# A change to a kernel

A Trainium2 kernel in raw Bass for eight cores. Each change is traced through the code before it is run; then its result is given, and at the end why.

## The reference

~~~python
import jax, jax.numpy as jnp
from jax import lax
import numpy as np
D_MODEL = 1024
BATCH = 8
SEQ = 4096
DEPTH = 1
CHUNK = 64
SUB = 16
N_SUB = CHUNK // SUB
HG_DK = 128
HG_HEADS = D_MODEL // HG_DK
HG_DV = D_MODEL // HG_HEADS
HG_WIDTH = HG_HEADS * HG_DK
HG_VWIDTH = HG_HEADS * HG_DV
CONV_WIDTH = D_MODEL
CONV_TAPS = 31
FFN_HIDDEN = -(-8 * D_MODEL // (3 * 256)) * 256
DEEPNORM_ALPHA = (2 * DEPTH) ** 0.25
DEEPNORM_BETA = (8 * DEPTH) ** -0.25
LN_EPS = 1e-5
IN_WIDTH = 2 * HG_WIDTH + 2 * HG_VWIDTH + 2 * CONV_WIDTH + 2 * D_MODEL
IN_SPLITS = [HG_WIDTH,
             2 * HG_WIDTH,
             2 * HG_WIDTH + HG_VWIDTH,
             2 * HG_WIDTH + 2 * HG_VWIDTH,
             2 * HG_WIDTH + 2 * HG_VWIDTH + CONV_WIDTH,
             2 * HG_WIDTH + 2 * HG_VWIDTH + 2 * CONV_WIDTH,
             2 * HG_WIDTH + 2 * HG_VWIDTH + 2 * CONV_WIDTH + D_MODEL]
kernel_name = "hgrn2_conformer_conv_gated_hybrid"
def layer_norm(x, g, b):
    xf = x.astype(jnp.float32)
    mu = jnp.mean(xf, axis=-1, keepdims=True)
    var = jnp.mean(jnp.square(xf - mu), axis=-1, keepdims=True)
    y = (xf - mu) * lax.rsqrt(var + LN_EPS) * g.astype(jnp.float32) + b.astype(jnp.float32)
    return y.astype(x.dtype)
def rms_norm(x, g):
    xf = x.astype(jnp.float32)
    y = xf * lax.rsqrt(jnp.mean(jnp.square(xf), axis=-1, keepdims=True) + LN_EPS)
    return y * g.astype(jnp.float32)
def _hgrn2_chunk_step(state, inp):
    q, k, v, g = inp
    bsz, h = q.shape[0], q.shape[1]
    b = jnp.cumsum(g, axis=2)
    o = jnp.einsum('bhck,bhkv->bhcv', q * jnp.exp(b), state)
    qs = q.reshape(bsz, h, N_SUB, SUB, HG_DK)
    ks = k.reshape(bsz, h, N_SUB, SUB, HG_DK)
    vs = v.reshape(bsz, h, N_SUB, SUB, HG_DV)
    bs = b.reshape(bsz, h, N_SUB, SUB, HG_DK)
    tri = jnp.tril(jnp.ones((SUB, SUB), dtype=bool))
    diff = bs[:, :, :, :, None, :] - bs[:, :, :, None, :, :]
    decay = jnp.exp(jnp.where(tri[:, :, None], diff, -jnp.inf))
    a_diag = jnp.einsum('bhntk,bhnsk,bhntsk->bhnts', qs, ks, decay)
    o_diag = jnp.einsum('bhnts,bhnsv->bhntv', a_diag, vs)
    ref = jnp.concatenate([jnp.zeros_like(bs[:, :, :1, -1]), bs[:, :, :-1, -1]], axis=2)
    q_x = qs * jnp.exp(bs - ref[:, :, :, None, :])
    earlier = jnp.arange(CHUNK)[None, :] < (jnp.arange(N_SUB) * SUB)[:, None]
    k_exp = ref[:, :, :, None, :] - b[:, :, None, :, :]
    k_x = k[:, :, None] * jnp.exp(jnp.where(earlier[:, :, None], k_exp, -jnp.inf))
    a_cross = jnp.einsum('bhntk,bhnsk->bhnts', q_x, k_x)
    o_cross = jnp.einsum('bhnts,bhsv->bhntv', a_cross, v)
    o = o + (o_diag + o_cross).reshape(bsz, h, CHUNK, HG_DV)
    b_end = b[:, :, -1]
    k_end = k * jnp.exp(b_end[:, :, None, :] - b)
    state = jnp.exp(b_end)[..., None] * state + jnp.einsum('bhck,bhcv->bhkv', k_end, v)
    return state, o
def hgrn2_recurrence(q, k, v, g):
    bsz, seq = q.shape[0], q.shape[1]
    n = seq // CHUNK
    def to_chunks(t):
        return t.reshape(bsz, n, CHUNK, HG_HEADS, t.shape[-1]).transpose(1, 0, 3, 2, 4)
    state0 = jnp.zeros((bsz, HG_HEADS, HG_DK, HG_DV), jnp.float32)
    _, o = lax.scan(_hgrn2_chunk_step, state0, (to_chunks(q), to_chunks(k), to_chunks(v), to_chunks(g)))
    return o.transpose(1, 0, 3, 2, 4).reshape(bsz, seq, HG_HEADS, HG_DV)
def causal_depthwise_conv(u, w, bias):
    y = lax.conv_general_dilated(u, w[:, None, :].astype(u.dtype), window_strides=(1,),
                                 padding=[(CONV_TAPS - 1, 0)],
                                 dimension_numbers=('NWC', 'WIO', 'NWC'),
                                 feature_group_count=u.shape[-1])
    return y + bias.astype(u.dtype)
def setup_inputs(seed: int = 0) -> dict:
    key = jax.random.key(seed)
    ks = jax.random.split(key, 20)
    f32 = jnp.float32
    def nrm(k, shape, scale):
        return jax.random.normal(k, shape, f32) * scale
    return {
        "x": jax.random.normal(ks[0], (BATCH, SEQ, D_MODEL), f32),
        "w_in": nrm(ks[1], (DEPTH, D_MODEL, IN_WIDTH), D_MODEL ** -0.5),
        "lb_param": nrm(ks[2], (DEPTH + 1, HG_WIDTH), 0.1),
        "hg_norm_g": 1.0 + nrm(ks[3], (DEPTH, HG_DV), 0.01),
        "w_hg_out": nrm(ks[4], (DEPTH, HG_VWIDTH, D_MODEL), HG_VWIDTH ** -0.5),
        "conv_w": nrm(ks[5], (DEPTH, CONV_TAPS, CONV_WIDTH), CONV_TAPS ** -0.5),
        "conv_b": nrm(ks[6], (DEPTH, CONV_WIDTH), 0.01),
        "conv_ln_g": 1.0 + nrm(ks[7], (DEPTH, CONV_WIDTH), 0.01),
        "conv_ln_b": nrm(ks[8], (DEPTH, CONV_WIDTH), 0.01),
        "w_conv_out": nrm(ks[9], (DEPTH, CONV_WIDTH, D_MODEL), CONV_WIDTH ** -0.5),
        "w_out": nrm(ks[10], (DEPTH, D_MODEL, D_MODEL), D_MODEL ** -0.5 * DEEPNORM_BETA),
        "ln1_g": 1.0 + nrm(ks[11], (DEPTH, D_MODEL), 0.01),
        "ln1_b": nrm(ks[12], (DEPTH, D_MODEL), 0.01),
        "w_ffn_in": nrm(ks[13], (DEPTH, D_MODEL, 2 * FFN_HIDDEN), D_MODEL ** -0.5),
        "w_ffn_out": nrm(ks[14], (DEPTH, FFN_HIDDEN, D_MODEL), FFN_HIDDEN ** -0.5 * DEEPNORM_BETA),
        "ln2_g": 1.0 + nrm(ks[15], (DEPTH, D_MODEL), 0.01),
        "ln2_b": nrm(ks[16], (DEPTH, D_MODEL), 0.01),
    }
def reference(x, w_in, lb_param, hg_norm_g, w_hg_out, conv_w, conv_b, conv_ln_g, conv_ln_b,
              w_conv_out, w_out, ln1_g, ln1_b, w_ffn_in, w_ffn_out, ln2_g, ln2_b):
    dtype = x.dtype
    bsz, seq = x.shape[0], x.shape[1]
    lb_all = jnp.cumsum(jax.nn.softmax(lb_param.astype(jnp.float32), axis=0), axis=0)
    h = x
    for l in range(DEPTH):
        proj = h @ w_in[l]
        q_in, f_logit, i_in, o_gate, glu_v, glu_g, gate_a, gate_b = jnp.split(proj, IN_SPLITS, axis=-1)
        lb = lb_all[l]
        f = lb + (1.0 - lb) * jax.nn.sigmoid(f_logit.astype(jnp.float32))
        k = (1.0 - f).reshape(bsz, seq, HG_HEADS, HG_DK)
        g = jnp.log(f).reshape(bsz, seq, HG_HEADS, HG_DK)
        q = (jax.nn.silu(q_in.astype(jnp.float32)) * HG_DK ** -0.5).reshape(bsz, seq, HG_HEADS, HG_DK)
        v = i_in.astype(jnp.float32).reshape(bsz, seq, HG_HEADS, HG_DV)
        o = hgrn2_recurrence(q, k, v, g)
        o = rms_norm(o, hg_norm_g[l]).reshape(bsz, seq, HG_VWIDTH)
        o = (o * jax.nn.silu(o_gate.astype(jnp.float32))).astype(dtype)
        y_a = o @ w_hg_out[l]
        u = glu_v * jax.nn.sigmoid(glu_g)
        u = causal_depthwise_conv(u, conv_w[l], conv_b[l])
        u = jax.nn.silu(layer_norm(u, conv_ln_g[l], conv_ln_b[l]))
        y_b = u @ w_conv_out[l]
        mixed = jax.nn.sigmoid(gate_a) * y_a + jax.nn.sigmoid(gate_b) * y_b
        h = layer_norm(DEEPNORM_ALPHA * h + mixed @ w_out[l], ln1_g[l], ln1_b[l])
        gu = h @ w_ffn_in[l]
        ffn_g, ffn_u = jnp.split(gu, [FFN_HIDDEN], axis=-1)
        ffn = (jax.nn.silu(ffn_g) * ffn_u) @ w_ffn_out[l]
        h = layer_norm(DEEPNORM_ALPHA * h + ffn, ln2_g[l], ln2_b[l])
    return h
~~~

## The kernel

This version passes the check below. Parts that the changes do not touch are left out, as marked.

~~~python
import numpy as np
from contextlib import ExitStack
import concourse.bass as bass
import concourse.mybir as mybir
from concourse.bass_utils import run_bass_kernel_spmd
F32 = mybir.dt.float32
BF16 = mybir.dt.bfloat16
AF = mybir.ActivationFunctionType
ALU = mybir.AluOpType
D = 1024
NH = 8
FFN = 2816
# ... lines 13 to 19 left out
TS = 512
NST = SEQ // TS
NBLK = SEQ // 128
NSTEP = 4 * NST
TW = 158
CG = 16
# ... lines 26 to 31 left out
PP_N = 52
# ... lines 33 to 96 left out
def build_nc(S):
# ... lines 98 to 117 left out
    A = Sbuf(nc)
    es = ExitStack()
    with es:
# ... lines 121 to 126 left out
        pp = A.at("pp", take(PP_N * 4), [128, PP_N], F32)
        identB = A.at("identB", take(256), [128, 128], BF16)
        ones128 = A.at("ones128", take(256), [128, 128], BF16)
        ones1024 = A.at("ones1024", take(256), [128, 128], BF16)
# ... lines 131 to 137 left out
        cb = pp[:, 20:28]
# ... lines 139 to 190 left out
        hT = inR("hT", [128, 8, TS], BF16)
        part = A.at("part", ro + 8192, [128, 8, TS], F32)
        on0 = A.at("on0", ro + 24576, [128, 8, TS], BF16)
        cpre = inU("cpre", [128, 8, TS], F32)
        mixed = A.at("mixed", wo + 3 * 8192, [128, 8, TS], BF16)
        un = inU("un", [128, 8, TS], BF16)
        on2 = inU("on2", [128, 8, TS], BF16)
        scb = [inT(f"b{i}", [128, TS], BF16) for i in range(2)]
        cmean = inT("cmean", [128, TS], F32)
        crstd = inT("crstd", [128, TS], F32)
        sc = [inT(f"q{i}", [128, TS], F32) for i in range(4)]
# ... lines 202 to 209 left out
        def sem(name):
            return es.enter_context(nc.semaphore(name))
        pe_f, pe_q, pe_t, pe_a, pe_k, pe_og, pe_o, pe_v, pe_m = [sem("pe_" + n) for n in "f q t a k og o v m".split()]
        pe_glu, pe_conv = sem("pe_glu"), sem("pe_conv")
        pe_mg, pe_op, pe_f1, pe_f2, pe_ls = [sem("pe_" + n) for n in "mg op f1 f2 ls".split()]
        x0_cast, glu_tanh, y_act = sem("x0_cast"), sem("glu_tanh"), sem("y_act")
        f_tanh, q_silu, o_silu, o_sq, f_ln = [sem(n) for n in "f_tanh q_silu o_silu o_sq f_ln".split()]
        v_copy, ek_exp, en_exp, r_ln, r_exp, lb_tanh = [sem(n) for n in "v_copy ek_exp en_exp r_ln r_exp lb_tanh".split()]
        gate, f1_silu, hb_done, ln2_id = [sem(n) for n in "gate f1_silu hb_done ln2_id".split()]
        cv_sq, cv_mean, cv_lv, cv_rstd, un_done = [sem(n) for n in "cv_sq cv_mean cv_lv cv_rstd un_done".split()]
        ones_set, w8_cast, w0_cast, w1_cast, xt_cast = [sem(n) for n in "ones_set w8_cast w0_cast w1_cast xt_cast".split()]
        prep, mask_done, glu_u, y_dve = [sem(n) for n in "prep mask_done glu_u y_dve".split()]
        kt_copy, am_done, u_up, ot_done, f_scan = [sem(n) for n in "kt_copy am_done u_up ot_done f_scan".split()]
        qp_done, k3_done, ke_done, q2_done, on_done = [sem(n) for n in "qp_done k3_done ke_done q2_done on_done".split()]
# ... lines 224 to 230 stand in the diff
        d_v = {i: sem(f"d_v{i}") for i in (0, 1, 2, 4, 5, 6)}
        d_vp = {i: sem(f"d_vp{i}") for i in (0, 1, 2, 4, 5, 6)}
        d_vs = {i: sem(f"d_vs{i}") for i in (0, 1, 2, 4, 5, 6)}
        d_T = [sem(f"d_T{i}") for i in range(2)]
        d_w1 = [sem(f"d_w1_{i}") for i in range(5)]
        d_x = {t: sem(f"d_x{t}") for t in range(3, NST)}
        d_y = [sem(f"d_y{i}") for i in range(3)]
        d_os, d_on, d_xT2, d_pp, d_id, d_tab, d_lnt = [sem("d_" + n) for n in "os on xT2 pp id tab lnt".split()]
        d_cast = {g: sem(f"d_cast{g}") for g in (0, 9, 25)}
        d_cp = [sem(f"d_cp{q}") for q in range(4)]
        d_R = [sem(f"d_R{i}") for i in range(2)]
        d_out = [sem(f"d_out{i}") for i in range(2)]
        d_ht = [sem(f"d_ht{i}") for i in range(4)]
        d_stage = list(d_v.values()) + list(d_vs.values()) + d_T + d_ht + d_R
        loads = []
        def plan_loads():
            seq = [0, 4] * 4 + [0, 4, 2, 1] * 2 + [5, 6, 2, 1, 0, 4] * 64
            plain, cast, seen = {}, {}, set()
            def add(b, used, kc=8):
# ... lines 250 to 300 left out
        def one(i):
            return pst[:, i * 512:(i + 1) * 512]
# ... lines 303 to 312 left out
        def tensor_program(pe):
            def products(lst):
                for o, l, r, s0, s1 in lst:
                    i = pe.matmul(o, lhsT=l, rhs=r, start=s0, stop=s1)
                return i
# ... lines 318 to 434 left out
            def outputs(s):
# ... lines 436 to 445 left out
                products(lst).then_inc(pe_o, 1)
# ... lines 447 to 450 left out
            def merge_half(n, ps, py):
# ... lines 452 to 454 left out
                W, src = slots[o["slot"]], (xT2, on2, un) if i else (xT[:, 0], on0, un)
# ... lines 456 to 488 left out
            def merge_67(n):
                if n == 0:
                    pe.wait_ge(*y_copied(4 * CG - 1))
                    pe.wait_ge(*y_copied(4 * CG - 2))
                elif n == 3:
                    pe.wait_ge(cv_mean, 1)
                    pe.wait_ge(cv_var, 1)
# ... lines 496 to 498 left out
                merge_half(n, one(6), one(7))
            def merge_23(n):
                if n == 9:
                    pe.wait_ge(v_copy, NSTEP)
                else:
# ... lines 504 to 509 stand in the diff
            for s in range(1, NSTEP):
                p, t = divmod(s, NST)
# ... lines 512 to 523 left out
                run_units(s, AT_Q)
                half_at(s, AT_Q)
                keys(s)
# ... lines 527 to 538 stand in the diff
                    pe.wait_ge(kt_copy, 1)
                if t == 0:
# ... lines 541 to 550 left out
            keys(NSTEP)
            merge_67(10)
            state_terms(NSTEP)
            merge_23(11)
            outputs(NSTEP)
            ring = [6, 7, 2, 3, 0, 1, 4, 5]
            read_by = {6: (gate, 11), 7: (branch, 11), 2: (gate, 12), 3: (branch, 12),
                       0: (ot_done, NSTEP), 1: (ot_done, NSTEP), 4: (r_ln, NSTEP), 5: (r_ln, NSTEP)}
            taken = [0]
            def bank(done, value):
                b = ring[taken[0] % 8]
                taken[0] += 1
                pe.wait_ge(*read_by[b])
                read_by[b] = (done, value)
                return one(b)
            def merge_ring(n):
                merge_half(n, bank(gate, n + 1), bank(branch, n + 1))
# ... lines 568 to 585 stand in the diff
                        o = loads[op_load[i] + nb]
                        pe.wait_ge(*o["here"])
                        if tb == 0 and nb == 0:
                            pe.wait_ge(mix, 8 * (i + 1))
                        ps = bank(op_res, 8 * i + 2 * tb + nb + 1)
                        products([(ps, mixed[:, kc, tb * 128:(tb + 1) * 128], slots[o["slot"]][:, kc, :], kc == 0, kc == 7)
                                  for kc in range(8)]).then_inc(pe_op, 1)
            def ffn_in(i):
                for tb in range(4):
                    pe.wait_ge(d_ht[tb], OFF + 16 * (i + 1))
                for jj in range(NFF):
# ... lines 597 to 599 left out
                    pg, pu = bank(f1_silu, NFF * i + jj + 1), bank(f1_act, NFF * i + jj + 1)
                    for ps, c in ((pg, jc), (pu, 256 + jc)):
# ... lines 602 to 611 stand in the diff
                    for g in range(3):
                        pe.wait_ge(f1_act, NFF * i + min(8 * g + 8, NFF))
                        o = loads[f2_load[i, nb] + g]
                        pe.wait_ge(*o["here"])
                        inst = products([(ps, actb[:, kc, tb * 128:(tb + 1) * 128], slots[o["slot"]][:, kc % 8, :],
# ... lines 617 to 619 left out
            for n in range(16, 32):
                merge_ring(n)
# ... lines 622 to 635 left out
        def scalar_program(act):
# ... lines 637 to 643 left out
            def run_units(s, at):
                for n in behind[s][at]:
# ... lines 646 to 653 left out
                    elif units[n][1] % 2:
                        G = units[n][1]
                        act.wait_ge(pe_conv, G + 1)
# ... lines 657 to 723 left out
            def conv_square(i, j, out):
                act.wait_ge(d_cp[j // 2], 16 * (i + 1))
                ac(out, cpre[:, j, :], AF.Square, bias=cb[:, j:j + 1]).then_inc(cv_sq, 1)
# ... lines 727 to 735 left out
            def conv_mean(i, ps):
                ac(cmean[:], ps, AF.Copy).then_inc(cv_mean, 1)
            def half_at(s, at):
                if (s, at) in HALF_AT:
                    merge_gate(HALF_AT[s, at], one(6))
                for j in SHIFT_AT.get((s, at), ()):
                    if j == 0:
                        act.wait_ge(pe_v, 24)
# ... lines 744 to 762 left out
            for s in range(2, NSTEP):
# ... lines 764 to 771 left out
                if s == 29:
                    act.wait_ge(pe_ls, 1)
# ... lines 774 to 786 left out
            merge_gate(8, one(6))
            merge_gate(9, one(2))
            merge_gate(10, one(6))
            merge_gate(11, one(2))
            out_square(NSTEP)
            ring = [6, 7, 2, 3, 0, 1, 4, 5]
            taken = [0]
            def bank():
                taken[0] += 1
                return one(ring[(taken[0] - 1) % 8])
            def merge_ring(n):
                ps = bank()
                bank()
                merge_gate(n, ps)
# ... lines 801 to 823 stand in the diff
                conv_silu(1, j)
            def hidden_copy(i, tb):
# ... lines 826 to 833 left out
            def silu_f1(i, jj, ps):
# ... lines 835 to 839 left out
                ac(sc[jj % 2][:], ps, AF.Silu).then_inc(f1_silu, 1)
            def later_square(i, j):
# ... lines 842 to 848 stand in the diff
            for n in range(16, 32):
                merge_ring(n)
                if n in (19, 21, 23, 25):
                    hidden_copy(0, (n - 19) // 2)
            for i in range(NST):
                if i:
                    for _ in range(4):
                        bank()
                    for tb in range(4):
                        hidden_copy(i, tb)
                    for _ in range(8 + 4):
                        bank()
                    ln2_scale(i - 1, 0)
                    ln2_scale(i - 1, 1)
                    if i + 1 < NST:
                        for n in range(16 * (i + 1), 16 * (i + 2)):
                            merge_ring(n)
# ... lines 866 to 869 left out
                for jj in range(NFF):
                    ps = bank()
                    bank()
# ... lines 873 to 875 left out
                    if i + 2 < NST:
                        if jj < 8:
                            later_square(i + 2, jj)
# ... lines 879 to 885 stand in the diff
                            act.wait_ge(pe_mg, 32 * (i + 2))
                        if 13 <= jj < 21:
# ... lines 888 to 890 left out
        def vector_program(dve):
            def tt(out, a, b, op):
                return dve.tensor_tensor(out=out, in0=a, in1=b, op=op)
            def ts(out, a, s1, s2, op0, op1):
                return dve.tensor_scalar(out=out, in0=a, scalar1=s1, scalar2=s2, op0=op0, op1=op1)
            def stt(out, a, s, b, op0, op1):
                return dve.scalar_tensor_tensor(out=out, in0=a, scalar=s, in1=b, op0=op0, op1=op1)
            def glu_mul(no, q, k, ps):
                dve.wait_ge(glu_tanh, no + 1)
                sg, u = sg1[no % 2], ub[q % 2]
                if q > 1 and k == 0:
                    dve.wait_ge(pe_conv, CG * (q - 1))
                if q < 3:
                    stt(u[:, :, 1 + k, :], quad(sg[:]), 1.0, quad(ps[:, 0:256]), ALU.add, ALU.mult).then_inc(glu_u, 1)
# ... lines 905 to 910 left out
            def run_units(s, at):
                for n in behind[s][at]:
# ... lines 913 to 915 left out
                    elif units[n][1] % 2 == 0:
                        G = units[n][1]
                        dve.wait_ge(pe_conv, G + 1)
# ... lines 919 to 949 left out
            tt(pp[:, 44:48], pp[:, 20:24], pp[:, 24:28], ALU.add).then_inc(prep, 1)
# ... lines 951 to 959 left out
            ts(lbt[:, 3, :], lbt[:, 0, :], 0.25, 0.75, ALU.mult, ALU.add).then_inc(prep, 1)
# ... lines 961 to 970 left out
            def state(s):
# ... lines 972 to 975 left out
                for b in range(4):
                    for h in range(2):
# ... lines 978 to 980 left out
                        stt(U[h][:, g % 6, :], U[h][:, (g - 1) % 6, :], rb[(s - 1) % 2][:, h, 2 * b:2 * b + 1],
                            H2[:, h * 512 + b * 128:h * 512 + (b + 1) * 128], ALU.mult, ALU.add).then_inc(u_up, 1)
# ... lines 983 to 985 left out
            def scans(s):
                for h in range(2):
                    dve.wait_ge(f_ln, 2 * s + h + 1)
                    dve.tensor_tensor_scan(out=F2[:, h, ::-1], data0=smask[:], data1=F2[:, h, ::-1], initial=0.0,
                                           op0=ALU.mult, op1=ALU.add).then_inc(f_scan, 1)
# ... lines 991 to 996 left out
            def scaled_keys(s):
                E = Eb[s % 2]
# ... lines 999 to 1007 left out
            def state_queries(s):
                dve.wait_ge(r_done, s + 1)
                dve.wait_ge(qp_done, 2 * s + 2)
                tt(by64(flat(Q2[:])), by64(flat(Qp[:])), rb[s % 2][:].rearrange("p h c -> p (h c)").unsqueeze(2)
                   .broadcast_to([128, 16, 64]), ALU.mult).then_inc(q2_done, 1)
            def out_norm(s):
# ... lines 1014 to 1017 left out
                tt(flat(onst[:]), flat(ot[:]), flat(rs1[:]), ALU.mult).then_inc(on_done, 1)
            def merge_branch(n, py):
                i, j, c = MERGE[n]
                sa = part[:, j, :] if (i, c) == (0, 0) else sc[2 * (j % 2) + c][:]
                dve.wait_ge(pe_mg, 2 * n + 2)
                dve.wait_ge(gate, n + 1)
                stt(sa, sa, 1.0, py, ALU.add, ALU.mult).then_inc(branch, 1)
# ... lines 1025 to 1038 stand in the diff
                dve.wait_ge(cv_m2, i + 1)
                tt(sc[3][:], ps, sc[2][:], ALU.subtract).then_inc(cv_var, 1)
            def conv_norm(i, j):
                ta = sc[4 + j % 2 if i else j % 2]
                if j > 1:
                    dve.wait_ge(un_done, 8 * i + j - 1)
                stt(ta[:], cpre[:, j, :], cb[:, j:j + 1], cmean[:], ALU.add, ALU.subtract).then_inc(cv_ta, 1)
                dve.wait_ge(cv_rstd, i + 1)
                dve.wait_ge(cv_ta, 8 * i + j + 1)
                tt(ta[:], ta[:], crstd[:], ALU.mult).then_inc(cv_tb, 1)
            def half_at(s, at):
                if (s, at) in HALF_AT:
                    merge_branch(HALF_AT[s, at], one(7))
# ... lines 1052 to 1058 stand in the diff
            x1_cast(3)
            w1_cast_of(0)
# ... lines 1061 to 1067 left out
            dve.tensor_tensor_scan(out=mask[:, ::-1], data0=mask[:, ::-1], data1=identB[:, ::-1], initial=0.0,
                                   op0=ALU.mult, op1=ALU.add).then_inc(mask_done, 1)
# ... lines 1070 to 1085 left out
            for s in range(2, NSTEP):
                run_units(s, AT_F)
                half_at(s, AT_F)
# ... lines 1089 to 1094 stand in the diff
                    conv_var(0, one(7))
                state(s)
# ... lines 1097 to 1107 left out
            merge_branch(8, one(7))
            merge_branch(9, one(3))
            keys(NSTEP)
            merge_branch(10, one(7))
# ... lines 1112 to 1125 stand in the diff
                taken[0] += 1
                return one(ring[(taken[0] - 1) % 8])
            def merge_ring(n):
                bank()
                merge_branch(n, bank())
# ... lines 1131 to 1142 stand in the diff
                if tb == 0 and nb == 0:
                    dve.wait_ge(d_R[i % 2], OFF + 16 * (i // 2 + 1))
                r = Rb[i % 2][:, tb, nb * 512:(nb + 1) * 512]
                stt(r, r, 2.0 * ALPHA, ps, ALU.mult, ALU.add).then_inc(op_res, 1)
# ... lines 1147 to 1152 left out
            def ln1_close(i, tb):
# ... lines 1154 to 1157 left out
                ts(st[:, 14:15], st[:, 13:14], 4.0 * LN_EPS, None, ALU.add, ALU.bypass).then_inc(ep1, 1)
# ... lines 1159 to 1163 left out
            def ln1_rstd(i, tb):
# ... lines 1165 to 1167 left out
                stt(R[:, tb, :], R[:, tb, :], st[:, 15:16], lnt[:, 1, :], ALU.mult, ALU.add).then_inc(ln1_b, 1)
            def f2_residual(i, k, ps):
# ... lines 1170 to 1173 left out
                stt(r, r, ALPHA, ps, ALU.mult, ALU.add).then_inc(f2_res, 1)
# ... lines 1175 to 1179 left out
                if nb == 1:
# ... lines 1181 to 1183 left out
                    ts(st[:, 34:35], st[:, 33:34], LN_EPS, None, ALU.add, ALU.bypass).then_inc(ep2, 1)
# ... lines 1185 to 1193 left out
                ln1_rstd(i, 3)
            def act_mul(i, jj, ps):
# ... lines 1196 to 1209 stand in the diff
            dve.wait_ge(pe_mg, 2 * 16)
            for j in range(8):
                conv_norm(1, j)
                residual(0, j // 2, j % 2, banks[j])
            for tb in range(4):
# ... lines 1215 to 1220 left out
                bank()
                merge_branch(16 + tb, bank())
            ln1_rstd(0, 3)
            for n in range(20, 32):
                merge_ring(n)
# ... lines 1226 to 1233 stand in the diff
                        f2_residual(i - 1, k, bank())
                    outproj(i, [bank() for _ in range(8)])
                    for k in range(4, 8):
                        f2_residual(i - 1, k, bank())
                    if i + 1 < NST:
                        for n in range(16 * (i + 1), 16 * (i + 2)):
                            merge_ring(n)
                if i:
                    dve.wait_ge(pe_f2, 8 * i)
                for jj in range(NFF):
                    bank()
                    act_mul(i, jj, bank())
                    if i + 2 >= NST:
                        continue
# ... lines 1248 to 1264 stand in the diff
            R, st = Rb[(NST - 1) % 2], stt_[3]
            for k in range(8):
                f2_residual(NST - 1, k, bank())
            dve.wait_ge(rstd2, 4 * NST)
            for h in range(2):
# ... lines 1270 to 1272 left out
                stt(R[:, 3, c], R[:, 3, c], st[:, 35:36], lnt[:, 3, c], ALU.mult, ALU.add).then_inc(ln2_b, 1)
        def gpsimd_program(pool):
# ... lines 1275 to 1278 left out
            free = {9: (xt_cast, 4), 2: (xt_cast, 4), 3: (pe_glu, 32), 10: (pe_v, 8), 4: (pe_q, 8), 5: (pe_glu, 64),
# ... lines 1280 to 1291 left out
            def ends_of_chunks(s):
# ... lines 1293 to 1313 left out
                tt = pool.tensor_tensor(out=r[:, :, 0:8:2], in0=E[:, :, 0:8:2], in1=E[:, :, 1:8:2], op=ALU.mult)
                tt.then_inc(r_done, 1)
                if t == 0:
                    pool.memset(U[0][:, 5, :], 0.0)
                    pool.memset(U[1][:, 5, :], 0.0).then_inc(u_zero, 1)
# ... lines 1319 to 1324 stand in the diff
                if pieces:
                    pool.wait_ge(pe_f, s + 1)
# ... lines 1327 to 1334 left out
                    pool.wait_ge(o_silu, s + 1)
                    w1_piece(*piece)
# ... lines 1337 to 1343 stand in the diff
                if s == 3:
                    pool.wait_ge(glu_u, 15)
                    pool.dma_start(out=tabb_d, in_=tab_d).then_inc(d_tab, 16)
            def load_x2(i):
                if i == 1:
                    pool.wait_ge(d_os, 16 * NSTEP)
# ... lines 1350 to 1353 left out
            def power(out, st, a, done, ready, n):
                pool.wait_ge(ready, n)
                pool.tensor_tensor(out=out, in0=st[:, a:a + 1], in1=c_mhalf, op=ALU.pow).then_inc(done, 1)
# ... lines 1357 to 1365 left out
            def ln2_affine(i, tb):
# ... lines 1367 to 1370 left out
                pool.tensor_tensor(out=rk, in0=rk, in1=lnt[:, 3, :], op=ALU.add).then_inc(ln2_add, 1)
            def direct(b):
# ... lines 1373 to 1377 left out
                w, n = slots[o["slot"]][:].rearrange("p a b -> p (a b)"), o["kc"] * 256
                for k in range(2):
# ... lines 1380 to 1385 stand in the diff
            for b in range(19, 25):
                direct(b)
            for i in range(1, NST):
                for tb in range(4):
                    ln1_power(i, tb)
                for tb in range(4):
                    ln2_power(i - 1, tb)
# ... lines 1393 to 1413 stand in the diff
                    ln2_affine(NST - 1, tb)
        def sync_program(sp):
            def dma(out, in_):
                return sp.dma_start(out=out, in_=in_)
            n = [0]
            def stage(dst, src):
                dma(dst, src).then_inc(d_stage[n[0]], 16)
# ... lines 1421 to 1423 left out
            dma(pp[:], pp_d).then_inc(d_pp, 16)
# ... lines 1425 to 1429 left out
            sp.wait_ge(w0_cast, 8)
            sp.wait_ge(x0_cast, 8)
# ... lines 1432 to 1435 left out
            def taps(G):
                if G > 1:
                    sp.wait_ge(pe_conv, G - 1)
                dma(Tt[G % 2][:], bass.AP(tabb_d.tensor, G * CG * TW, [[1, 128], [1, CG * TW]])).then_inc(d_T[G % 2], 16)
            def store_y(G):
                sp.wait_ge(*y_copied(G))
                dma(bass.AP(ys_h, G * CG * S, [[128, 128], [4 * S, 4], [1, 128]]), yst[G % 3][:]).then_inc(d_y[G % 3], 16)
# ... lines 1443 to 1450 left out
            def store_on(s):
                p, t = divmod(s - 1, NST)
                sp.wait_ge(on_done, s)
                dma(ons_d[t, :, 2 * p:2 * p + 2, :], onst[:]).then_inc(d_os, 16)
            def load(k):
# ... lines 1456 to 1459 left out
                if o["before"] is None:
                    sp.wait_ge(*first_free[o["slot"]])
                else:
                    before = loads[o["before"]]
                    sp.wait_ge(*before["used"])
                    if before["direct"]:
                        sp.wait_ge(d_vs[o["slot"]], OFF + 16 * before["nth"])
                if b < NCAST:
                    sp.wait_ge(d_cast[0 if b < 9 else 9], 32 * (9 if b < 9 else NCAST - 9))
                elif b > 24:
                    sp.wait_ge(d_cast[25], 64)
                else:
                    first = loads[first_of[b]]
                    sp.wait_ge(d_vs[first["slot"]], OFF + 16 * first["nth"])
                dma(slots[o["slot"]][:].rearrange("p a b -> p (a b)")[:, 0:m], w2b_d[b, :, 0:m]
                    ).then_inc(d_v[o["slot"]], 16)
            def keep(b):
                o = loads[first_of[b]]
                m = o["kc"] * 512
                sp.wait_ge(*o["here"])
# ... lines 1480 to 1482 left out
            def load_conv(i, q):
                if i == 0:
                    for b in range(3):
                        m = [G for G in range(CG * (q + 1)) if G % 3 == b]
                        sp.wait_ge(d_y[b], 16 * len(m))
                    sp.wait_ge(pe_conv, 3 * CG)
                else:
                    sp.wait_ge(cv_ta, 8 * (i - 1) + 8)
                dma(cpre[:, 2 * q:2 * q + 2, :], bass.AP(ys_h, 2 * q * 128 * S + i * TS, [[S, 128], [128 * S, 2], [1, TS]])
                    ).then_inc(d_cp[q], 16)
            def load_on(i):
                if i < 2:
                    sp.wait_ge(d_os, 16 * (3 * NST + i + 1))
                if i == 0:
                    sp.wait_ge(pe_v, 28)
                    sp.wait_ge(pe_glu, 128)
                elif i == 1:
                    sp.wait_ge(pe_conv, 4 * CG)
                else:
                    sp.wait_ge(pe_mg, 32 * i)
                    sp.wait_ge(d_os, 16 * NSTEP)
                dma((on2 if i else on0)[:], ons_d[i]).then_inc(d_on, 16)
            def load_R(i):
                if i == 0:
                    sp.wait_ge(pe_v, 31)
                elif i == 1:
                    sp.wait_ge(q2_done, NSTEP)
                    sp.wait_ge(en_exp, 2 * NSTEP)
                    sp.wait_ge(r_done, NSTEP)
                else:
                    sp.wait_ge(d_out[i % 2], 64 * (i // 2))
                dma(Rb[i % 2][:], x_d[i * TS:(i + 1) * TS, :].rearrange("(tb p) d -> p tb d", p=128)
                    ).then_inc(d_R[i % 2], 16)
            def hidden(i, tb):
                sp.wait_ge(hb_done, 4 * i + tb + 1)
# ... lines 1518 to 1524 stand in the diff
                dma(out_d[i * TS + tb * 128:i * TS + (tb + 1) * 128, :], Rb[i % 2][:, tb, :]).then_inc(d_out[i % 2], 16)
            for s in range(NSTEP):
                if s == 5:
                    sp.wait_ge(d_tab, 16)
                    sp.wait_ge(glu_u, 25)
# ... lines 1530 to 1570 left out
            sp.wait_ge(pe_mg, 32)
            sp.wait_ge(mix, 8)
# ... lines 1573 to 1627 left out
def pack_params(lb_param, hg_norm_g, conv_b, conv_ln_g, conv_ln_b):
    pp = np.zeros((128, PP_N), np.float32)
# ... lines 1630 to 1670 left out
def make_in_maps(x, w_in, lb_param, hg_norm_g, w_hg_out, conv_w, conv_b, conv_ln_g, conv_ln_b,
                 w_conv_out, w_out, ln1_g, ln1_b, w_ffn_in, w_ffn_out, ln2_g, ln2_b):
    f = lambda a: np.ascontiguousarray(np.asarray(a, dtype=np.float32))
    pp = pack_params(f(lb_param), f(hg_norm_g)[0], f(conv_b)[0], f(conv_ln_g)[0], f(conv_ln_b)[0])
# ... lines 1675 to 1694 left out
~~~

## The check

Each version is built for the chip and then run in the instruction-level simulator with its race detector on. The run must end, and the outputs must be finite and agree with the reference within bounds. A version can fail by a data race, a semaphore race, a deadlock, NaN or inf, wrong values, a read of memory that it has not written, or a refusal by the build. The simulator fills memory that was never written with NaN and refuses most reads of bytes that still belong to an earlier tile.

## Change 1, to the kernel above

~~~diff
--- before.py
+++ after.py
@@ -224,7 +224,7 @@
         branch, mix, op_res, f1_act, f2_res = [sem(n) for n in "branch mix op_res f1_act f2_res".split()]
         bn1, ag1, ep1, ln1_a, ln1_b = [sem(n) for n in "bn1 ag1 ep1 ln1_a ln1_b".split()]
         bn2, ag2, ep2, ln2_a, ln2_b = [sem(n) for n in "bn2 ag2 ep2 ln2_a ln2_b".split()]
-        cv_shift, cv_b, cv_m2, cv_var, cv_ta, cv_tb = [sem("cv_" + n) for n in "shift b m2 var ta tb".split()]
+        cv_b, cv_m2, cv_var, cv_ta, cv_tb = [sem("cv_" + n) for n in "b m2 var ta tb".split()]
         cv_s1, cv_s2 = sem("cv_s1"), sem("cv_s2")
         e_copy, r_done, u_zero = sem("e_copy"), sem("r_done"), sem("u_zero")
         rstd1, rstd2, nb2, ln2_mul, ln2_add = [sem(n) for n in "rstd1 rstd2 nb2 ln2_mul ln2_add".split()]
@@ -504,6 +504,10 @@
                     pe.wait_ge(gate, n - 1)
                     pe.wait_ge(branch, n - 1)
                 merge_half(n, one(2), one(3))
+            def conv_sums(i, pS1, pS2):
+                for k, ps in enumerate((pS1, pS2)):
+                    pe.wait_ge(cv_b, 2 * i + k + 1)
+                    pe.matmul(ps, lhsT=ones1024[:], rhs=scb[k][:], start=True, stop=True).then_inc(pe_ls, 1)
             def half_at(s, at):
                 if (s, at) in HALF_AT:
                     merge_67(HALF_AT[s, at])
@@ -527,12 +531,9 @@
                 run_units(s, AT_A)
                 half_at(s, AT_A)
                 if s == 29:
-                    pe.wait_ge(cv_shift, 8)
-                    pe.wait_ge(cv_sq, 8)
                     pe.wait_ge(gate, 3)
                     pe.wait_ge(branch, 3)
-                    for ps, src in ((one(6), un), (one(7), mixed)):
-                        products([(ps, ones1024[:], src[:, j, :], j == 0, j == 7) for j in range(8)]).then_inc(pe_ls, 1)
+                    conv_sums(0, one(6), one(7))
                 state_terms(s)
                 pe.wait_ge(q_silu, s + 1)
                 if s == 1:
@@ -568,18 +569,9 @@
             merge_ring(12)
             squares(NSTEP)
             merge_ring(13)
-            pS1, pS2 = bank(cv_mean, 2), bank(cv_var, 2)
-            def sums_of_tile_1(js):
-                for j in js:
-                    pe.wait_ge(cv_shift, 9 + j)
-                    pe.wait_ge(cv_sq, 9 + j)
-                    pe.matmul(pS1, lhsT=ones1024[:], rhs=hT[:, 2 * j % 8, :], start=j == 0, stop=j == 7)
-                    pe.matmul(pS2, lhsT=ones1024[:], rhs=hT[:, 2 * j % 8 + 1, :], start=j == 0, stop=j == 7
-                              ).then_inc(pe_ls, 1)
-            sums_of_tile_1(range(0, 4))
             merge_ring(14)
+            conv_sums(1, bank(cv_mean, 2), bank(cv_var, 2))
             merge_ring(15)
-            sums_of_tile_1(range(4, 8))
             def outproj(i):
                 for tb in range(4):
                     for nb in range(2):
@@ -602,10 +594,7 @@
                         products([(ps, W[:, kc, c:c + 128], hT[:, kc, :], kc == 0, kc == 7) for kc in range(8)]
                                  ).then_inc(pe_f1, 1)
                     if jj == 10 and i + 2 < NST:
-                        for k, done in ((0, cv_mean), (1, cv_var)):
-                            ps = bank(done, i + 3)
-                            pe.wait_ge(cv_b, 2 * i + k + 1)
-                            pe.matmul(ps, lhsT=ones1024[:], rhs=scb[k][:], start=True, stop=True).then_inc(pe_ls, 1)
+                        conv_sums(i + 2, bank(cv_mean, i + 3), bank(cv_var, i + 3))
             def ffn_out(i, groups):
                 for tb, nb in groups:
                     ps = bank(f2_res, 8 * i + groups_of(i).index((tb, nb)) + 1)
@@ -801,23 +790,19 @@
             def square_1(j):
                 if j == 0:
                     act.wait_ge(pe_v, NSTEP)
-                if j >= 4:
-                    act.wait_ge(pe_ls, 2 + j - 3)
-                conv_square(1, j, hT[:, 2 * j % 8 + 1, :])
+                conv_square(1, j, hT[:, j, :])
             square_1(0)
             square_1(1)
             merge_ring(12)
             out_rstd(NSTEP)
-            square_1(2)
-            square_1(3)
+            for j in range(2, 8):
+                square_1(j)
             merge_ring(13)
+            merge_ring(14)
             pS1, pS2 = bank(), bank()
-            merge_ring(14)
-            for j in range(4, 8):
-                square_1(j)
+            act.wait_ge(pe_ls, 3)
+            conv_mean(1, pS1)
             merge_ring(15)
-            act.wait_ge(pe_ls, 2 + 8)
-            conv_mean(1, pS1)
             conv_rstd(1)
             act.wait_ge(pe_mg, 2 * 16)
             for j in range(8):
@@ -842,7 +827,7 @@
                 if j < 2:
                     act.wait_ge(mix, 8 * i)
                 else:
-                    act.wait_ge(cv_s2, 7 * (i - 2) + j - 1)
+                    act.wait_ge(cv_s2, 7 * i + j - 1)
                 conv_square(i, j, sc[2 + j % 2][:])
             for _ in range(8):
                 bank()
@@ -879,7 +864,7 @@
                         if jj == 10:
                             pS1, pS2 = bank(), bank()
                         if jj == 11:
-                            act.wait_ge(pe_ls, 10 + 2 * i + 1)
+                            act.wait_ge(pe_ls, 2 * i + 5)
                             conv_mean(i + 2, pS1)
                         if jj == 12:
                             conv_rstd(i + 2)
@@ -1025,14 +1010,26 @@
                 if (i == 0 and c == 1) or (i == 1 and j < 2 and c == 1) or (i and c == 0 and (i > 1 or j > 1)):
                     dve.wait_ge(branch, n + 1)
                     if i == 0 and j == 0:
-                        dve.wait_ge(pe_ls, 2)
+                        dve.wait_ge(cv_s2, 7)
                     if i and j == 0:
                         dve.wait_ge(pe_op, 8 * i)
                     other = part[:, j, :] if i == 0 else sc[2 * (j % 2) + 1 - c][:]
                     tt(mixed[:, j, :], sa, other, ALU.add).then_inc(mix, 1)
-            def shift(i, j, out):
+            def sum1(i, j):
+                if j > 1:
+                    dve.wait_ge(cv_s1, 7 * i + j - 1)
+                dve.wait_ge(d_cp[0], 16 * (i + 1))
                 dve.wait_ge(d_cp[j // 2], 16 * (i + 1))
-                ts(out, cpre[:, j, :], cb[:, j:j + 1], None, ALU.add, ALU.bypass).then_inc(cv_shift, 1)
+                tt(cmean[:], cpre[:, 0, :] if j == 1 else cmean[:], cpre[:, j, :], ALU.add).then_inc(cv_s1, 1)
+            def sums_copy(i, k):
+                if i:
+                    dve.wait_ge(pe_ls, 2 * i)
+                if k == 0:
+                    dve.wait_ge(cv_s1, 7 * (i + 1))
+                    ts(scb[0][:], cmean[:], pp[:, 44:45], None, ALU.add, ALU.bypass).then_inc(cv_b, 1)
+                else:
+                    dve.wait_ge(cv_s2, 7 * (i + 1))
+                    dve.tensor_copy(out=scb[1][:], in_=crstd[:]).then_inc(cv_b, 1)
             def conv_var(i, ps):
                 dve.wait_ge(cv_mean, i + 1)
                 tt(sc[2][:], cmean[:], cmean[:], ALU.mult).then_inc(cv_m2, 1)
@@ -1052,7 +1049,8 @@
                 for j in SHIFT_AT.get((s, at), ()):
                     if j == 0:
                         dve.wait_ge(pe_conv, 4 * CG)
-                    shift(0, j, un[:, j, :])
+                    else:
+                        sum1(0, j)
                 for j in NORM_AT.get((s, at), ()):
                     conv_norm(0, j)
             scans(0)
@@ -1089,6 +1087,9 @@
                 run_units(s, AT_Q)
                 half_at(s, AT_Q)
                 keys(s)
+                if s == 29:
+                    sums_copy(0, 0)
+                    sums_copy(0, 1)
                 run_units(s, AT_A)
                 if s == 29:
                     dve.wait_ge(pe_ls, 2)
@@ -1112,14 +1113,6 @@
             state(NSTEP)
             merge_branch(11, one(3))
             out_gate(NSTEP)
-            def shift_1(j):
-                if j == 0:
-                    dve.wait_ge(pe_v, NSTEP)
-                if j >= 4:
-                    dve.wait_ge(pe_ls, 2 + j - 3)
-                shift(1, j, hT[:, 2 * j % 8, :])
-            for j in range(4):
-                shift_1(j)
             ring = [6, 7, 2, 3, 0, 1, 4, 5]
             taken = [0]
             def bank():
@@ -1131,12 +1124,13 @@
             merge_ring(12)
             out_norm(NSTEP)
             merge_ring(13)
+            sums_copy(1, 0)
+            sums_copy(1, 1)
+            merge_ring(14)
             pS1, pS2 = bank(), bank()
-            merge_ring(14)
-            for j in range(4, 8):
-                shift_1(j)
+            dve.wait_ge(pe_ls, 4)
+            conv_var(1, pS2)
             merge_ring(15)
-            conv_var(1, pS2)
             def residual(i, tb, nb, ps):
                 n = 8 * i + 2 * tb + nb
                 dve.wait_ge(pe_op, n + 1)
@@ -1196,14 +1190,9 @@
                 dve.wait_ge(pe_f1, 2 * (NFF * i + jj) + 2)
                 dve.wait_ge(f1_silu, NFF * i + jj + 1)
                 tt(actb[:, jj, :], sc[jj % 2][:], ps, ALU.mult).then_inc(f1_act, 1)
-            def sum1(j):
-                if j > 1:
-                    dve.wait_ge(cv_s1, j - 1)
-                dve.wait_ge(d_cp[j // 2], 16 * 3)
-                tt(cmean[:], cpre[:, 0, :] if j == 1 else cmean[:], cpre[:, j, :], ALU.add).then_inc(cv_s1, 1)
             def sum2(j):
                 if j > 1:
-                    dve.wait_ge(cv_s2, j - 1)
+                    dve.wait_ge(cv_s2, 14 + j - 1)
                 dve.wait_ge(cv_sq, 16 + j + 1)
                 tt(crstd[:], sc[2][:] if j == 1 else crstd[:], sc[2 + j % 2][:], ALU.add).then_inc(cv_s2, 1)
             banks = [bank() for _ in range(8)]
@@ -1226,8 +1215,8 @@
                 if n == 20:
                     dve.wait_ge(un_done, 16)
                 if n % 2:
-                    sum1((n - 19) // 2)
-            sum1(7)
+                    sum1(2, (n - 19) // 2)
+            sum1(2, 7)
             for i in range(NST):
                 if i:
                     for k in range(4):
@@ -1248,17 +1237,13 @@
                     if i == 0 and 1 <= jj < 8:
                         sum2(jj)
                     if jj == 8:
-                        dve.wait_ge(cv_s1, 7 * (i + 1))
-                        if i:
-                            dve.wait_ge(pe_ls, 10 + 2 * i)
-                        ts(scb[0][:], cmean[:], pp[:, 44:45], None, ALU.add, ALU.bypass).then_inc(cv_b, 1)
+                        sums_copy(i + 2, 0)
                     if jj == 9:
-                        dve.wait_ge(cv_s2, 7 * (i + 1))
-                        dve.tensor_copy(out=scb[1][:], in_=crstd[:]).then_inc(cv_b, 1)
+                        sums_copy(i + 2, 1)
                     if jj == 10:
                         pS1, pS2 = bank(), bank()
                     if jj == 11:
-                        dve.wait_ge(pe_ls, 10 + 2 * i + 2)
+                        dve.wait_ge(pe_ls, 2 * i + 6)
                         conv_var(i + 2, pS2)
                     if 12 <= jj < 20:
                         conv_norm(i + 2, jj - 12)
@@ -1319,6 +1304,19 @@
             def cast(b, k):
                 pool.dma_start(out=w2b_d[b, :, k * 2048:(k + 1) * 2048], in_=w2_d[b, :, k * 2048:(k + 1) * 2048]
                                ).then_inc(d_cast[0 if b < 9 else 9 if b < 25 else 25], 16)
+            def sum1(i, j):
+                pool.wait_ge(d_cp[0], 16 * (i + 1))
+                pool.wait_ge(d_cp[j // 2], 16 * (i + 1))
+                if j > 1:
+                    pool.wait_ge(cv_s1, 7 * i + j - 1)
+                pool.tensor_tensor(out=cmean[:], in0=cpre[:, 0, :] if j == 1 else cmean[:], in1=cpre[:, j, :],
+                                   op=ALU.add).then_inc(cv_s1, 1)
+            def sum2(i, j, first, sq):
+                pool.wait_ge(cv_sq, 8 * i + j + 1)
+                if j > 1:
+                    pool.wait_ge(cv_s2, 7 * i + j - 1)
+                pool.tensor_tensor(out=crstd[:], in0=first if j == 1 else crstd[:], in1=sq, op=ALU.add
+                                   ).then_inc(cv_s2, 1)
             for s in range(NSTEP):
                 blocks = (s - 2 if s < NCAST + 2 else s - NCAST + 23,) if 2 <= s < NCAST + 4 else ()
                 pieces = w1_pieces[s]
@@ -1337,7 +1335,14 @@
                 for b in blocks:
                     pool.wait_ge(o_sq, s)
                     cast(b, 0)
+                if s == 28:
+                    pool.wait_ge(pe_conv, 4 * CG)
+                    for j in range(1, 6):
+                        sum2(0, j, mixed[:, 0, :], mixed[:, j, :])
                 ends_of_chunks(s)
+                if s == 28:
+                    for j in range(6, 8):
+                        sum2(0, j, mixed[:, 0, :], mixed[:, j, :])
                 for b in blocks:
                     pool.wait_ge(on_done, s)
                     cast(b, 1)
@@ -1380,6 +1385,10 @@
                     pool.dma_start(out=w[:, k * n:(k + 1) * n], in_=w2_d[b, :, k * n:(k + 1) * n]
                                    ).then_inc(d_vp[o["slot"]], 16)
             load_x2(1)
+            pool.wait_ge(cv_tb, 8)
+            for j in range(1, 8):
+                sum1(1, j)
+                sum2(1, j, hT[:, 0, :], hT[:, j, :])
             for tb in range(4):
                 ln1_power(0, tb)
             load_x2(2)
@@ -1393,21 +1402,10 @@
                     ln2_affine(i - 1, tb)
                 if i + 2 < NST:
                     load_x2(i + 2)
-                    m = 7 * i
                     pool.wait_ge(cv_tb, 8 * (i + 2))
                     for j in range(1, 8):
-                        pool.wait_ge(d_cp[j // 2], 16 * (i + 3))
-                        if j == 1:
-                            pool.wait_ge(d_cp[0], 16 * (i + 3))
-                        else:
-                            pool.wait_ge(cv_s1, m + j - 1)
-                        pool.tensor_tensor(out=cmean[:], in0=cpre[:, 0, :] if j == 1 else cmean[:], in1=cpre[:, j, :],
-                                           op=ALU.add).then_inc(cv_s1, 1)
-                        pool.wait_ge(cv_sq, 8 * (i + 2) + j + 1)
-                        if j > 1:
-                            pool.wait_ge(cv_s2, m + j - 1)
-                        pool.tensor_tensor(out=crstd[:], in0=sc[2][:] if j == 1 else crstd[:], in1=sc[2 + j % 2][:],
-                                           op=ALU.add).then_inc(cv_s2, 1)
+                        sum1(i + 2, j)
+                        sum2(i + 2, j, sc[2][:], sc[2 + j % 2][:])
             for tb in range(4):
                 ln2_power(NST - 1, tb)
                 if tb < 3:
@@ -1518,7 +1516,7 @@
                 if tb == 0:
                     sp.wait_ge(pe_f1, 44 * i)
                     if i == 0:
-                        sp.wait_ge(pe_ls, 10)
+                        sp.wait_ge(cv_s2, 14)
                 sp.dma_start_transpose(out=hT[:, :, tb * 128:(tb + 1) * 128], in_=hb[tb % 2][:]).then_inc(d_ht[tb], 16)
             def store_out(i, tb):
                 sp.wait_ge(ln2_add, 4 * i + tb + 1)
~~~

### Trace

1. Hunks in order.
- Semaphores: `cv_shift` goes.
- PE: new `conv_sums(i, pS1, pS2)`, `scb[k]` against `ones1024`, two `pe_ls` per tile. It is used at s == 29 (banks 6, 7), for tile 1 (now after `merge_ring(14)`) and for later tiles.
- ACT: tile 1 squares go to `hT[:, j, :]`, all before `merge_ring(13)`; `conv_mean(1)` moves ahead of `merge_ring(15)`; `cv_s2` and `pe_ls` counts change.
- DVE: `mixed` guard becomes `cv_s2, 7`; `shift` becomes `sum1` into `cmean`; new `sums_copy` into `scb`; `conv_var(1)` moves ahead of `merge_ring(15)`.
- Pool: `sum1`/`sum2` for tiles 0 and 1, into `cmean` and `crstd`.
- SP: `hT` transpose waits `cv_s2, 14`.

2. Counts of `pe_ls`. Tile i yields 2i+1 and 2i+2. Tile 0: ACT waits 1, DVE 2. Tile 1: 3 and 4. Tile i+2: `2 * i + 5` and `2 * i + 6`. All agree. `sums_copy(i, 0)` overwrites `scb[0]` after `pe_ls` 2i, the last read of tile i-1. `cv_b` reaches 2i+k+1 as `conv_sums` asks.

3. Counts of `cv_s1` and `cv_s2`, seven per tile. Tile 0 ends at 7, tile 1 at 14. DVE's tile 2 `sum2` at j = 2 waits 15; `later_square(2, 2)` waits 14+1 = 15 before rewriting `sc[2]`; j = 7 waits 20. The Pool version uses 7i+j-1, the same number. These counts hold.

4. Tile 0 memory. Do `cmean` and `crstd` get written while the taps are live there? DVE passes `dve.wait_ge(pe_conv, 4 * CG)` at j == 0, and Pool waits `pe_conv, 4 * CG` at s == 28; 64 is the last conv group. The exact layout under `inT` is left out. ACT's write of `cmean` follows `pe_ls` 1, which follows `cv_b` 1, which follows DVE's read. The `mixed` overwrite by merges waits `cv_s2, 7`, so Pool's reads of the squares are finished. Closed on the printed lines.

5. Pool at s == 28 waits for `cv_sq` up to 8 after `ends_of_chunks(28)`. Could ACT's late squares depend on a later Pool step? `SHIFT_AT` is left out, so the placement cannot be counted; nothing printed shows a cycle.

6. Tile 1 on Pool. `pool.wait_ge(cv_tb, 8)` follows DVE's eighth `conv_norm(0, j)`, so the last reads of tile 0's `cmean` and `crstd` are done. `load_conv(2, q)` waits `cv_ta` 16, after DVE has passed `cv_s1` 14 in `sums_copy(1, 0)`, so Pool's reads of `cpre` precede the reload. `load_x2(1)` in front waits `d_os, 16 * NSTEP`, which needs `on_done` 32 from `out_norm(NSTEP)`; DVE issues that before `sums_copy(1, 0)`, so this much is no cycle. `hT` squares sit behind `pe_v` 32, and the transposes wait `cv_s2` 14.

7. Operands. Pool touches only SBUF (`mixed`, `hT`, `cpre`, `sc`, `cmean`, `crstd`). The Trainium skill's PSUM page bars GpSimd from PSUM, and none of these is PSUM. `conv_sums` writes 512 fp32, one bank, with start and stop both set.

8. Ring banks. PE takes 12:(6,7), 13:(2,3), 14:(0,1), sums:(4,5), 15:(6,7). ACT takes banks after 14, DVE also after 14. The three agree; `read_by` for 4 and 5 becomes `cv_mean, 2` and `cv_var, 2`. No bank mismatch.

9. Scratch around tile 1's variance. `conv_var` writes `sc[2]` (`tt(sc[2][:], cmean[:], cmean[:], ALU.mult)`) and then `sc[3]` (`tt(sc[3][:], ps, sc[2][:], ALU.subtract).then_inc(cv_var, 1)`). It formerly came after DVE's `merge_ring(15)`, and ACT's `conv_mean(1)` formerly also came after ACT's. Who uses `sc[3]` in merge 15? `merge_branch` has `sa = part[:, j, :] if (i, c) == (0, 0) else sc[2 * (j % 2) + c][:]`, and `stt(sa, sa, 1.0, py, ...)` after `gate` n+1, so ACT's `merge_gate` wrote `sa`.

10. Which (i, j, c) is n = 15? The table is left out, but `pe_mg` 32 closes tile 0, so it has n = 0 to 15. For i == 0 the completing half is c == 1, with eight c == 0 results kept in `part`, and the one guard on `mixed` sits at j == 0, which makes j == 0 the first c == 1 half. Ascending order gives n = 15 as (0, 7, 1), hence `sc[2 * 1 + 1]` = `sc[3]`. Merge 13 is `sc[3]` and 14 is `sc[1]`.

11. The orders now. DVE: merge 14, wait `pe_ls` 4, `conv_var(1)` writing `sc[3]`, then merge 15. ACT: merge 14, wait `pe_ls` 3, `conv_mean(1)`, then `merge_gate(15)` writing `sc[3]`, then `conv_rstd(1)`, which needs the variance in `sc[3]`. PE: `conv_sums(1)`, then merge 15 behind `gate` 13 and `branch` 13 for banks 6 and 7.

12. Does anything order ACT's write of `sc[3]` for gate 15 against DVE's variance write? ACT needs merge 15's gate product and presumably the release of `sc[3]` by merge 13. PE's banks give `gate` 13 and `branch` 13, both earlier than `conv_var(1)`. `cv_mean` 2 orders DVE after ACT's mean, but ACT's gate comes after that mean, so DVE's subtract and ACT's gate run side by side. On ACT, `cv_var` 2 is awaited only by the variance reader, behind the gate in its queue. The overview in the Trainium skill says engines run independently and synchronise only through semaphores. The waits inside `merge_gate` are left out, but no hunk changes it, and the old order needed no `cv_var` there.

13. Could a lucky order save the values? If the gate lands after the variance, `conv_rstd(1)` reads the gate's values instead; if before, DVE's merge 15 reads the variance as its gate. DVE's `stt` on `sc[3]` is also unordered with ACT's `conv_rstd(1)` read, since `gate` 16 comes before that read. Both orders damage data, and the pair is unordered on every schedule.

14. Remaining: the removed `shift` writes to `un` and `hT` leave no reader, since PE reads `scb` only.

15. Weighing: the counts, banks and tile 0 accumulation hold on the printed lines. The scratch clash on `sc[3]` between `merge_gate(15)` and `conv_var(1)` is the fault expected; the race detector should report it before wrong values can be compared. A hang from unseen placement is a lesser possibility. Forecast: data race.

Verdict before the run: it fails with a data race (chance of passing: 13 in 100).

### Result

The version produced NaN or inf.

~~~text
NonfiniteError: dt.float32@sb_q3_67_109_set:[[512, 128], [1, 512]]_acted has 32611 nan elements, 49.76043701171875%
~~~

## Trying a fix

Steps 9 to 13 found it: `q3` is `sc[3]`. With 49.76% NaN, 32611 elements, the likely source is `conv_rstd(1)` taking a logarithm of signed gate values, step 13's first order. The repair puts the variance after merge 15.

~~~diff
--- before.py
+++ after.py
@@ -1129,7 +1129,7 @@
             merge_ring(14)
             pS1, pS2 = bank(), bank()
+            merge_ring(15)
             dve.wait_ge(pe_ls, 4)
             conv_var(1, pS2)
-            merge_ring(15)
             def residual(i, tb, nb, ps):
                 n = 8 * i + 2 * tb + nb
~~~

DVE's merge 15 waits for `gate` 16, so `conv_var(1)` now writes `sc[3]` after ACT's gate and after DVE's own uses of it; `cv_var` 2 then releases `conv_rstd(1)`. Banks 4 and 5 are still taken before merge 15. `conv_mean(1)` needs nothing from that merge, so no cycle appears. The remaining risk is a race of the new Pool sums or `hT` squares with buffers in left-out layout lines, hidden until now by the NaN. Chance of passing: 84 in 100.

The patched version passed the check.

The run confirms that the order of `merge_ring(15)` and `conv_var(1, pS2)` on DVE decided the result; the patched version was not run on a chip. The patch cures the fault and keeps the new sums, giving up only the variance ahead of merge 15; ACT's mean stays ahead of it. That `conv_rstd` takes a logarithm rests on left-out lines. The pass covers the change as a whole; no run tested its other hunks alone.

## Why change 1 failed

The deciding rule comes from the code and the Trainium skill's overview: engines run independently and synchronise only through semaphores, so two engines that write one scratch tile need an awaited order. Before the change, DVE's queue gave it: merge 15's wait for `gate` 16 stood in front of the variance's write. A chip would be harmed too (not run): either order loses a value.

The trace in hindsight. Step 15 went wrong: "the race detector should report it before wrong values can be compared". The trace had the clash in steps 9 to 13, then assumed that the detector speaks before any value check. Step 13 said only that `conv_rstd(1)` "reads the gate's values instead" and did not carry them into that function. The check forbids NaN, and the names `cv_var`, `cv_lv` and `cv_rstd` point to a logarithm of the variance; a signed gate there gives NaN while the kernel is still running.

Step 1 is wrong in one item: "`sum1`/`sum2` for tiles 0 and 1" on Pool. For tile 0 Pool calls only `sum2`; DVE calls `sum1(0, j)` in its `half_at`. The verdict does not turn on it.

The likely timing could be read as well: PE's `conv_sums(1, ...)` stands before `merge_ring(15)`, and the gate needs merge 15's products, so the variance is likely first and the gate second. That makes the NaN order the probable one.

The missing order in step 12 still stands on the printed lines, although the message reports no race. The recounted waits, ring banks and scratch indices in steps 2, 3, 8 and 10 hold. The hang that step 15 kept as a lesser possibility does not occur in the patched version, which leaves the placement in question untouched.

To carry over. When a statistic is moved ahead of another task on one engine's queue, list every scratch tile both use, and check that the other engine's write of that tile, and the last use of what it wrote, are ordered before the statistic lands, or that the write is held back until the statistic's last reader is done. Then carry the clobbered value into its reader, since a signed value under a logarithm ends the run as NaN.
